# Sharing the first weight strip's low-part subtraction between GpSimd and VectorE in the projection-and-selection stage, with the `lo_ready` counts rebased

A Trainium2 kernel in raw Bass, reviewed for correctness before it was run.

## The reference

~~~python
import jax, jax.numpy as jnp
from jax import lax
import numpy as np
D_MODEL = 1024
BATCH = 1
SEQ = 1024
DEPTH = 2
HEAD_DIM = 64
N_HEADS = D_MODEL // HEAD_DIM
N_HEADS_A = N_HEADS // 2
N_HEADS_B = N_HEADS - N_HEADS_A
N_HEADS_C = N_HEADS
IDX_HEADS = 16
IDX_DIM = 64
TOPK_MAX = 256
DIL_PATTERNS = ((128, 1), (512, 4), (2048, 16))
Q_BLOCK = 128
D_FF = 2816
CONV_WIDTH = 3
P_DIM = 256
ROPE_THETA = 10000.0
EPS = 1e-6
N_EVEN = (DEPTH + 1) // 2
N_ODD = DEPTH // 2
EVEN_SPLITS = (N_HEADS_A * HEAD_DIM,) * 3 + (N_HEADS_A,) + (N_HEADS_B * HEAD_DIM,) * 3 + (IDX_HEADS * IDX_DIM, IDX_DIM, IDX_HEADS)
WIN_EVEN = int(sum(EVEN_SPLITS))
WIN_ODD = 3 * N_HEADS_C * HEAD_DIM
kernel_name = "fox_dsa_dilated_hybrid_trunk"
def rmsnorm(x, g):
    xf = x.astype(jnp.float32)
    y = xf * lax.rsqrt(jnp.mean(xf * xf, axis=-1, keepdims=True) + EPS)
    return (y * g.astype(jnp.float32)).astype(x.dtype)
def rope(x, pos):
    half = x.shape[-1] // 2
    inv_freq = ROPE_THETA ** (-jnp.arange(half, dtype=jnp.float32) / half)
    ang = pos.astype(jnp.float32)[:, None] * inv_freq[None, :]
    cos = jnp.cos(ang)[None, :, None, :]
    sin = jnp.sin(ang)[None, :, None, :]
    xf = x.astype(jnp.float32)
    x1, x2 = xf[..., :half], xf[..., half:]
    return jnp.concatenate([x1 * cos - x2 * sin, x2 * cos + x1 * sin], axis=-1).astype(x.dtype)
def fox_attention(q, k, v, log_f):
    B, S, H, D = q.shape
    scale = D ** -0.5
    c = jnp.cumsum(log_f, axis=1).transpose(0, 2, 1)
    kpos = jnp.arange(S)
    def block(i):
        t0 = i * Q_BLOCK
        qb = lax.dynamic_slice_in_dim(q, t0, Q_BLOCK, axis=1)
        cb = lax.dynamic_slice_in_dim(c, t0, Q_BLOCK, axis=2)
        s = jnp.einsum('bqhd,bkhd->bhqk', qb, k, preferred_element_type=jnp.float32) * scale
        s = s + cb[..., :, None] - c[..., None, :]
        qpos = t0 + jnp.arange(Q_BLOCK)
        causal = kpos[None, :] <= qpos[:, None]
        prob = jax.nn.softmax(jnp.where(causal[None, None], s, -jnp.inf), axis=-1)
        return jnp.einsum('bhqk,bkhd->bqhd', prob.astype(v.dtype), v)
    out = lax.map(block, jnp.arange(S // Q_BLOCK))
    return out.transpose(1, 0, 2, 3, 4).reshape(B, S, H, D)
def dsa_attention(q, k, v, q_idx, k_idx, w_idx, topk):
    B, S, H, D = q.shape
    scale = D ** -0.5
    kpos = jnp.arange(S)
    gather = jax.vmap(lambda arr, idx: arr[idx])
    def block(i):
        t0 = i * Q_BLOCK
        qpos = t0 + jnp.arange(Q_BLOCK)
        qi = lax.dynamic_slice_in_dim(q_idx, t0, Q_BLOCK, axis=1)
        wi = lax.dynamic_slice_in_dim(w_idx, t0, Q_BLOCK, axis=1).astype(jnp.float32)
        qb = lax.dynamic_slice_in_dim(q, t0, Q_BLOCK, axis=1)
        logits = jnp.einsum('bqhd,bkd->bqhk', qi, k_idx, preferred_element_type=jnp.float32)
        score = jnp.einsum('bqh,bqhk->bqk', wi, jax.nn.relu(logits))
        visible = kpos[None, :] <= qpos[:, None]
        score = jnp.where(visible[None], score, -jnp.inf)
        _, sel = lax.top_k(score, topk)
        valid = sel <= qpos[None, :, None]
        ks = gather(k, sel)
        vs = gather(v, sel)
        s = jnp.einsum('bqhd,bqkhd->bhqk', qb, ks, preferred_element_type=jnp.float32) * scale
        s = jnp.where(valid[:, None], s, -jnp.inf)
        prob = jax.nn.softmax(s, axis=-1)
        return jnp.einsum('bhqk,bqkhd->bqhd', prob.astype(v.dtype), vs)
    out = lax.map(block, jnp.arange(S // Q_BLOCK))
    return out.transpose(1, 0, 2, 3, 4).reshape(B, S, H, D)
def dilated_window(q, k, v, window, dil):
    B, S, H, D = q.shape
    span = window // dil
    unit = dil * Q_BLOCK
    s_pad = -(-S // unit) * unit
    n_chunk = s_pad // unit
    scale = D ** -0.5
    def to_sub(x):
        x = jnp.pad(x, ((0, 0), (0, s_pad - S), (0, 0), (0, 0)))
        x = x.reshape(B, s_pad // dil, dil, H, D).transpose(0, 2, 1, 3, 4)
        return x.reshape(B, dil, n_chunk, Q_BLOCK, H, D)
    def with_prev(x):
        prev = jnp.pad(x, ((0, 0), (0, 0), (1, 0), (0, 0), (0, 0), (0, 0)))[:, :, :-1]
        return jnp.concatenate([prev, x], axis=3)
    qs = to_sub(q)
    kk = with_prev(to_sub(k))
    vv = with_prev(to_sub(v))
    s = jnp.einsum('brcqhd,brckhd->brchqk', qs, kk, preferred_element_type=jnp.float32) * scale
    qi = jnp.arange(Q_BLOCK)[:, None]
    kj = jnp.arange(2 * Q_BLOCK)[None, :]
    dist = qi + Q_BLOCK - kj
    band = (dist >= 0) & (dist <= span)
    before_start = (jnp.arange(n_chunk) == 0)[:, None, None] & (kj < Q_BLOCK)[None]
    mask = band[None] & ~before_start
    s = jnp.where(mask[None, None, :, None], s, -jnp.inf)
    m = jnp.max(s, axis=-1, keepdims=True)
    e = jnp.exp(s - m)
    den = jnp.sum(e, axis=-1)
    o = jnp.einsum('brchqk,brckhd->brcqhd', e, vv.astype(jnp.float32)) / den.transpose(0, 1, 2, 4, 3)[..., None]
    lse = (m[..., 0] + jnp.log(den)).transpose(0, 1, 2, 4, 3)
    o = o.reshape(B, dil, s_pad // dil, H, D).transpose(0, 2, 1, 3, 4).reshape(B, s_pad, H, D)[:, :S]
    lse = lse.reshape(B, dil, s_pad // dil, H).transpose(0, 2, 1, 3).reshape(B, s_pad, H)[:, :S]
    return o, lse
def dilated_attention(q, k, v):
    outs, lses = [], []
    for window, dil in DIL_PATTERNS:
        o, lse = dilated_window(q, k, v, window, dil)
        outs.append(o)
        lses.append(lse)
    alpha = jax.nn.softmax(jnp.stack(lses, axis=0), axis=0)
    return jnp.einsum('pbsh,pbshd->bshd', alpha, jnp.stack(outs, axis=0)).astype(q.dtype)
def even_mixer(h, w_in, b_f, qn_a, kn_a, qn_b, kn_b, w_out):
    B, S, _ = h.shape
    pos = jnp.arange(S)
    topk = min(TOPK_MAX, S // 4)
    proj = h @ w_in
    cuts = [int(c) for c in np.cumsum(EVEN_SPLITS)[:-1]]
    qa, ka, va, fa, qb, kb, vb, qi, ki, wi = jnp.split(proj, cuts, axis=-1)
    heads = lambda t, n: t.reshape(B, S, n, HEAD_DIM)
    qa = rmsnorm(heads(qa, N_HEADS_A), qn_a)
    ka = rmsnorm(heads(ka, N_HEADS_A), kn_a)
    log_f = jax.nn.log_sigmoid(fa.astype(jnp.float32) + b_f.astype(jnp.float32))
    out_a = fox_attention(qa, ka, heads(va, N_HEADS_A), log_f)
    qb = rope(rmsnorm(heads(qb, N_HEADS_B), qn_b), pos)
    kb = rope(rmsnorm(heads(kb, N_HEADS_B), kn_b), pos)
    qi = rope(qi.reshape(B, S, IDX_HEADS, IDX_DIM), pos) * (IDX_DIM ** -0.5)
    ki = rope(ki[:, :, None, :], pos)[:, :, 0, :]
    wi = wi * (IDX_HEADS ** -0.5)
    out_b = dsa_attention(qb, kb, heads(vb, N_HEADS_B), qi, ki, wi, topk)
    merged = jnp.concatenate([out_a.reshape(B, S, -1), out_b.reshape(B, S, -1)], axis=-1)
    return merged @ w_out
def odd_mixer(h, w_in, qn_c, kn_c, w_out):
    B, S, _ = h.shape
    pos = jnp.arange(S)
    q, k, v = jnp.split(h @ w_in, 3, axis=-1)
    q = rope(rmsnorm(q.reshape(B, S, N_HEADS_C, HEAD_DIM), qn_c), pos)
    k = rope(rmsnorm(k.reshape(B, S, N_HEADS_C, HEAD_DIM), kn_c), pos)
    v = v.reshape(B, S, N_HEADS_C, HEAD_DIM)
    return dilated_attention(q, k, v).reshape(B, S, -1) @ w_out
def causal_dwconv(x, w, b):
    c = x.shape[-1]
    y = lax.conv_general_dilated(x, w[:, None, :].astype(x.dtype), window_strides=(1,),
                                 padding=[(CONV_WIDTH - 1, 0)],
                                 dimension_numbers=('NWC', 'WIO', 'NWC'),
                                 feature_group_count=c)
    return y + b
def conv_ffn(h, w_gate, w_up, conv_w, conv_b, w_down):
    g = causal_dwconv(h @ w_gate, conv_w, conv_b)
    return (jax.nn.gelu(g) * (h @ w_up)) @ w_down
def setup_inputs(seed: int = 0) -> dict:
    key = jax.random.key(seed)
    ks = jax.random.split(key, 24)
    f32 = jnp.float32
    nrm = lambda k, shape, sc: jax.random.normal(k, shape, f32) * sc
    gain = lambda k, shape: 1.0 + 0.05 * jax.random.normal(k, shape, f32)
    return {
        "x": nrm(ks[0], (BATCH, SEQ, D_MODEL), 1.0),
        "p": nrm(ks[1], (DEPTH, BATCH, SEQ, P_DIM), 1.0),
        "norm_mix": gain(ks[2], (DEPTH, D_MODEL)),
        "w_in_even": nrm(ks[3], (N_EVEN, D_MODEL, WIN_EVEN), D_MODEL ** -0.5),
        "b_forget": 3.0 + 0.5 * jax.random.normal(ks[4], (N_EVEN, N_HEADS_A), f32),
        "q_norm_a": gain(ks[5], (N_EVEN, HEAD_DIM)),
        "k_norm_a": gain(ks[6], (N_EVEN, HEAD_DIM)),
        "q_norm_b": gain(ks[7], (N_EVEN, HEAD_DIM)),
        "k_norm_b": gain(ks[8], (N_EVEN, HEAD_DIM)),
        "w_in_odd": nrm(ks[9], (N_ODD, D_MODEL, WIN_ODD), D_MODEL ** -0.5),
        "q_norm_c": gain(ks[10], (N_ODD, HEAD_DIM)),
        "k_norm_c": gain(ks[11], (N_ODD, HEAD_DIM)),
        "w_out": nrm(ks[12], (DEPTH, D_MODEL, D_MODEL), 0.5 * D_MODEL ** -0.5),
        "norm_ffn": gain(ks[13], (DEPTH, D_MODEL)),
        "w_gate": nrm(ks[14], (DEPTH, D_MODEL, D_FF), D_MODEL ** -0.5),
        "w_up": nrm(ks[15], (DEPTH, D_MODEL, D_FF), D_MODEL ** -0.5),
        "conv_w": nrm(ks[16], (DEPTH, CONV_WIDTH, D_FF), CONV_WIDTH ** -0.5),
        "conv_b": nrm(ks[17], (DEPTH, D_FF), 0.02),
        "w_down": nrm(ks[18], (DEPTH, D_FF, D_MODEL), 0.5 * D_FF ** -0.5),
        "norm_ple": gain(ks[19], (DEPTH, D_MODEL)),
        "w_ple_gate": nrm(ks[20], (DEPTH, D_MODEL, D_MODEL), D_MODEL ** -0.5),
        "w_ple_proj": nrm(ks[21], (DEPTH, P_DIM, D_MODEL), 0.5 * P_DIM ** -0.5),
    }
def reference(x, p, norm_mix, w_in_even, b_forget, q_norm_a, k_norm_a, q_norm_b, k_norm_b,
              w_in_odd, q_norm_c, k_norm_c, w_out, norm_ffn, w_gate, w_up, conv_w, conv_b,
              w_down, norm_ple, w_ple_gate, w_ple_proj):
    for i in range(DEPTH):
        h = rmsnorm(x, norm_mix[i])
        j = i // 2
        if i % 2 == 0:
            x = x + even_mixer(h, w_in_even[j], b_forget[j], q_norm_a[j], k_norm_a[j],
                               q_norm_b[j], k_norm_b[j], w_out[i])
        else:
            x = x + odd_mixer(h, w_in_odd[j], q_norm_c[j], k_norm_c[j], w_out[i])
        h = rmsnorm(x, norm_ffn[i])
        x = x + conv_ffn(h, w_gate[i], w_up[i], conv_w[i], conv_b[i], w_down[i])
        gate = jax.nn.sigmoid(rmsnorm(x, norm_ple[i]) @ w_ple_gate[i])
        x = x + gate * (p[i] @ w_ple_proj[i])
    return x
_drawn_inputs = setup_inputs
def setup_inputs(seed=0):
    import zlib
    import numpy as np
    out = dict(_drawn_inputs(seed))
    spreads = {}
    factors = {'norm_mix': 4.154,
     'q_norm_a': 8.0,
     'k_norm_a': 8.0,
     'q_norm_b': 8.0,
     'k_norm_b': 8.0,
     'q_norm_c': 8.0,
     'k_norm_c': 8.0,
     'conv_b': 6.852,
     'norm_ple': 8.0}
    for name, (base, spread) in spreads.items():
        noise = np.random.default_rng([zlib.crc32(name.encode()), seed]).standard_normal(out[name].shape)
        drawn = base * np.exp(spread * noise) if base else spread * noise
        out[name] = __import__('jax').numpy.asarray(drawn.astype(out[name].dtype))
    for name, factor in factors.items():
        out[name] = (out[name] * factor).astype(out[name].dtype)
    return out
~~~

## The kernel before

This version passed the check below.

Parts that the change does not touch are left out, as marked.

~~~python
from collections import namedtuple
from contextlib import ExitStack
import numpy as np
import concourse.bass as bass
from concourse import mybir
ALU = mybir.AluOpType
ACT = mybir.ActivationFunctionType
AX_X = mybir.AxisListType.X
F32 = mybir.dt.float32
F32R = mybir.dt.float32r
BF16 = mybir.dt.bfloat16
I32 = mybir.dt.int32
P = 128
D = 1024
SEQ = 1024
NT = SEQ // P
KD = D // P
HD = 64
FF = 2816
NFB = FF // P
PD = 256
IDXH = 16
TOPK = 256
TSEL = TOPK // P
EPS = 1e-6
NEG = -1e30
DIL = ((128, 1), (512, 4), (2048, 16))
SCALE = HD ** -0.5
QA, KA, QB, KB_, QI = (512 * n for n in range(5))
PROJW = 3072
F_AT, KI_AT, WI_AT = 0, 8, 72
TAILW = 88
INDEX_SRC = [3080, 3592]
HEADS_SRC = [0, 512, 1544, 2056, 1024, 2568]
ODD_VALUES = (4, 5)
def host_tables():
# ... lines 37 to 47 left out
    fold = np.concatenate([np.tile(np.eye(HD), (2, 1)), np.zeros((P, HD))], 1)
# ... lines 49 to 57 left out
class Stage:
# ... lines 59 to 66 left out
    def sb(self, name, shape, dt=F32):
        return self.ctx.enter_context(self.nc.sbuf_tensor(f"{self.name}_{name}", shape, dt))
    def ps(self, name, shape, dt=F32):
        return self.ctx.enter_context(self.nc.psum_tensor(f"{self.name}_{name}", shape, dt))
    def sem(self, name):
        self.used.append(self.nc.alloc_semaphore(f"{self.name}_{name}"))
# ... lines 73 to 79 left out
class Feed:
# ... lines 81 to 132 left out
    def rest(self, dve, t):
        for h in range(2):
            dve.wait_ge(self.rounded, 2 * t + h + 1)
            dve.tensor_tensor(self.lo[self.part(t, h)], self.banks[t % 2][h].rearrange("p (k n) -> p k n", n=P),
                              self.hi[self.part(t, h)].bitcast(F32), ALU.subtract).then_inc(self.rested, 1)
    def ready(self, pe, t):
        pe.wait_ge(self.rested, 2 * (t + 1))
def index_projection_stage(nc, name, x, x_src, square, square_src, gain, hi, lo, strips, tails, proj, at, tail, rope):
    S = len(strips)
    CH = 4
    kc = KD // CH
    TW = 96
    half = SEQ // 2
    HALF = HD // 2
    ident = square[:, 0, :]
    with Stage(nc, name) as st:
# ... lines 149 to 170 left out
        def _(sp):
            def load(n):
                s, c = n // CH, n % CH
                if n >= 2:
                    sp.wait_ge(lo_ready, n - 1)
                sp.dma_start(raw[:, n % 2, :, :], strips[s][c * kc * P:(c + 1) * kc * P, :]
                             .rearrange("(k p) n -> p k n", p=P)).then_inc(raw_in[n % 2], 16)
# ... lines 178 to 207 left out
        def _(act):
            def split(n):
                act.wait_ge(raw_in[n % 2], 16 * (n // 2 + 1))
                act.activation(w_hi[:, n // CH, n % CH * kc:(n % CH + 1) * kc, :], raw[:, n % 2, :, :], ACT.Copy).then_inc(hi_ready, 1)
            def square(t):
                act.wait_ge(x_in[t], 16)
# ... lines 214 to 246 left out
        def _(pool):
            def low(n):
                pool.wait_ge(hi_ready, n + 1)
                part = (slice(None), n // CH, slice(n % CH * kc, (n % CH + 1) * kc), slice(0, 512))
                pool.tensor_tensor(w_lo[part], raw[:, n % 2, :, :], w_hi[part].bitcast(F32), ALU.subtract).then_inc(lo_ready, 1)
            feed.prepare(pool)
            feed.root(pool, 0)
# ... lines 254 to 265 left out
        def _(dve):
# ... lines 267 to 270 left out
            def rotate(u):
# ... lines 272 to 284 left out
                dve.tensor_tensor(o[:, :, 0, :], a[:, :, 0, :], o[:, :, 0, :], ALU.add).then_inc(copied, 1)
                dve.tensor_tensor(o[:, :, 1, :], a[:, :, 1, :], o[:, :, 1, :], ALU.subtract).then_inc(copied, 1)
            scale(0)
            scale(1)
# ... lines 289 to 291 left out
            for u in range(NT * S):
# ... lines 293 to 298 left out
                if u == 6:
                    dve.wait_ge(tail_hi, 1)
                    dve.tensor_tensor(wt_lo[:, :, 0:TAILW], raw_t[:, :, 0:TAILW], wt_hi[:, :, 0:TAILW].bitcast(F32), ALU.subtract).then_inc(tail_lo, 1)
            key = tail[:, :, KI_AT:KI_AT + HD].rearrange("p t (i d) -> p t i d", i=2)
            part = feed.xn[:, 0, 0:NT * HD].rearrange("p (t i d) -> p t i d", i=2, d=HALF)
# ... lines 304 to 310 left out
            dve.tensor_tensor(key[:, :, 0, :], key[:, :, 0, :], part[:, :, 0, :], ALU.add).then_inc(key_step, 1)
            dve.tensor_tensor(key[:, :, 1, :], key[:, :, 1, :], part[:, :, 1, :], ALU.subtract).then_inc(key_step, 1)
        @block.tensor
        def _(pe):
# ... lines 315 to 317 left out
            for u in range(NT * S):
# ... lines 319 to 323 left out
                for k in range(KD):
                    if t == 0 and k % kc == 0:
                        pe.wait_ge(lo_ready, CH * s + k // kc + 1)
                    mm = mm3(pe, acc[:, u % 4, :], hi[:, k, t * P:(t + 1) * P], lo[:, k, t * P:(t + 1) * P],
                             w_hi[:, s, k, :], w_lo[:, s, k, :], k == 0, k == KD - 1)
# ... lines 329 to 346 left out
def projection_stage(nc, name, x, gain, hi, lo, ident, strips, proj, vsplit, stats):
    S = len(strips)
    QK = S - 2
    CH = 4
    kc = KD // CH
    G = 512 // HD
    with Stage(nc, name) as st:
# ... lines 354 to 369 left out
        NQK = NT * QK
        @block.sync
        def _(sp):
            def load(n):
                s, c = n // CH, n % CH
                if n >= 2:
                    sp.wait_ge(lo_ready, n - 1)
                sp.dma_start(raw[:, n % 2, :, :], strips[s][c * kc * P:(c + 1) * kc * P, :]
                             .rearrange("(k p) n -> p k n", p=P)).then_inc(raw_in[n % 2], 16)
# ... lines 379 to 397 left out
        def _(act):
            def split(n):
                s, c = n // CH, n % CH
                act.wait_ge(raw_in[n % 2], 16 * (n // 2 + 1))
                if s >= 2:
                    act.wait_ge(filled, NT * (s - 1))
                act.activation(w_hi[:, s % 2, c * kc:(c + 1) * kc, :], raw[:, n % 2, :, :], ACT.Copy).then_inc(hi_ready, 1)
            feed.square(act, 0)
            feed.square(act, 1)
# ... lines 407 to 437 left out
        def _(pool):
            def low(n):
                s, c = n // CH, n % CH
                pool.wait_ge(hi_ready, n + 1)
                part = (slice(None), s % 2, slice(c * kc, (c + 1) * kc), slice(0, 512))
                pool.tensor_tensor(w_lo[part], raw[:, n % 2, :, :], w_hi[part].bitcast(F32), ALU.subtract).then_inc(lo_ready, 1)
            def heads_rstd(s):
                part = stats[:, :, s * G:(s + 1) * G]
# ... lines 446 to 466 left out
        def _(dve):
# ... lines 468 to 472 left out
            for u in range(NT * S):
# ... lines 474 to 481 left out
                else:
                    v = u - NQK
                    dve.wait_ge(rounded, v + 1)
                    dve.tensor_tensor(vout[:, t % 2, :, 1, :], acc[:, u % 4, :].rearrange("p (h d) -> p h d", d=HD),
                                      vout[:, t % 2, :, 0, :].bitcast(F32), ALU.subtract).then_inc(rest_done, 1)
                if s == 0 and t + 2 < NT:
                    if t + 3 < NT:
# ... lines 489 to 491 left out
        def _(pe):
            feed.turn(pe, 0)
            feed.turn(pe, 1)
            for u in range(NT * S):
# ... lines 496 to 503 left out
                for k in range(KD):
                    if t == 0 and k % kc == 0:
                        pe.wait_ge(lo_ready, CH * s + k // kc + 1)
                    mm = mm3(pe, acc[:, u % 4, :], hi[:, k, t * P:(t + 1) * P], lo[:, k, t * P:(t + 1) * P],
                             w_hi[:, s % 2, k, :], w_lo[:, s % 2, k, :], k == 0, k == KD - 1)
# ... lines 509 to 511 left out
def output_stage(nc, name, merged, hi, lo, ident, w, x, x_src=None):
    S = 2
    CH = 4
    kc = KD // CH
    with Stage(nc, name) as st:
# ... lines 517 to 527 left out
        def _(sp):
            def load(n):
                s, c = n // CH, n % CH
                if n >= 2:
                    sp.wait_ge(lo_ready, n - 1)
                sp.dma_start(raw[:, n % 2, :, :], w[c * kc * P:(c + 1) * kc * P, s * 512:(s + 1) * 512]
                             .rearrange("(k p) n -> p k n", p=P)).then_inc(raw_in[n % 2], 16)
# ... lines 535 to 541 left out
        def _(act):
            def split(n):
                s, c = n // CH, n % CH
                act.wait_ge(raw_in[n % 2], 16 * (n // 2 + 1))
                act.activation(w_hi[:, s, c * kc:(c + 1) * kc, :], raw[:, n % 2, :, :], ACT.Copy).then_inc(hi_ready, 1)
            feed.round(act, 0)
            feed.round(act, 1)
# ... lines 549 to 555 left out
        def _(pool):
            for n in range(S * CH):
                s, c = n // CH, n % CH
                pool.wait_ge(hi_ready, n + 1)
                part = (slice(None), s, slice(c * kc, (c + 1) * kc), slice(0, 512))
                pool.tensor_tensor(w_lo[part], raw[:, n % 2, :, :], w_hi[part].bitcast(F32), ALU.subtract).then_inc(lo_ready, 1)
        @block.vector
        def _(dve):
# ... lines 564 to 575 left out
        def _(pe):
            feed.turn(pe, 0)
            feed.turn(pe, 1)
            for u in range(NT * S):
# ... lines 580 to 584 left out
                for k in range(KD):
                    if t == 0 and k % kc == 0:
                        pe.wait_ge(lo_ready, CH * s + k // kc + 1)
                    mm = mm3(pe, acc[:, u % 4, :], hi[:, k, t * P:(t + 1) * P], lo[:, k, t * P:(t + 1) * P],
                             w_hi[:, s, k, :], w_lo[:, s, k, :], k == 0, k == KD - 1)
# ... lines 590 to 592 left out
def ple_stage(nc, name, x, gain, ident, p_in, w_gate, w_proj):
    KP = PD // P
    KA_ = KD + KP
    CH = KA_ // 2
    SLOTS = 6
    UNITS = [(s, 4 * g + i) for g in range(2) for s in range(2) for i in range(4)]
    TURN_AFTER = {0: 2, 1: 3, 3: 4, 5: 5, 6: 6, 7: 7}
    P_TURN_AFTER = {2: 2, 4: 3}
    with Stage(nc, name) as st:
# ... lines 602 to 620 left out
        U = len(UNITS)
        @block.sync
        def _(sp):
            def load(n):
                s, c = n // CH, n % CH
                if n >= 2:
                    sp.wait_ge(lo_ready, n - 1)
                w, at = (w_gate, 2 * c) if c < KD // 2 else (w_proj, 2 * c - KD)
                sp.dma_start(raw[:, n % 2, :, :], w[at * P:(at + 2) * P, s * 512:(s + 1) * 512]
# ... lines 630 to 642 left out
        def _(act):
            def split(n):
                s, c = n // CH, n % CH
                act.wait_ge(raw_in[n % 2], 16 * (n // 2 + 1))
                act.activation(w_hi[:, s, 2 * c:2 * c + 2, :], raw[:, n % 2, :, :], ACT.Copy).then_inc(hi_ready, 1)
            def p_round(j):
                act.wait_ge(p_turned, j + 1)
# ... lines 650 to 682 left out
        def _(pool):
            def low(n):
                s, c = n // CH, n % CH
                pool.wait_ge(hi_ready, n + 1)
                part = w_hi[:, s, 2 * c:2 * c + 2, :]
                pool.tensor_tensor(w_lo[:, s, 2 * c:2 * c + 2, :], raw[:, n % 2, :, :], part.bitcast(F32), ALU.subtract).then_inc(lo_ready, 1)
            feed.prepare(pool)
            feed.root(pool, 0)
# ... lines 691 to 702 left out
        def _(dve):
            def p_rest(j):
# ... lines 705 to 707 left out
                dve.tensor_tensor(p_lo[part].rearrange("p k (t n) -> p t k n", n=P), bank.rearrange("p (t k n) -> p t k n", t=2, k=KP),
                                  p_hi[part].rearrange("p k (t n) -> p t k n", n=P).bitcast(F32), ALU.subtract).then_inc(p_rested, 1)
            feed.scale(dve, 0)
            feed.scale(dve, 1)
# ... lines 712 to 730 left out
        def _(pe):
# ... lines 732 to 744 left out
            for i, (s, t) in enumerate(UNITS):
# ... lines 746 to 749 left out
                for k in range(KD):
                    if t == 0 and k % 2 == 0:
                        pe.wait_ge(lo_ready, CH * s + k // 2 + 1)
                    mm3(pe, ps_g[:, i % 2, :], hi[:, k, tok], lo[:, k, tok], w_hi[:, s, k, :], w_lo[:, s, k, :], k == 0, k == KD - 1)
                if t == 0:
                    pe.wait_ge(lo_ready, CH * (s + 1))
                pe.wait_ge(p_rested, t // 2 + 1 if t >= 4 else 2)
                for k in range(KP):
# ... lines 758 to 769 left out
FOX_ORDER = Order(
# ... lines 771 to 788 left out
ROPE_ORDER = Order(
# ... lines 790 to 808 left out
def attention_stage(nc, name, proj, vsplit, q_at, k_at, v_at, nh, rope, q_gain, k_gain, rstd, q_grp, k_grp,
                    masks, decay, merged, m_at, ident, fold, causal, mask_load=None):
    FOX = decay is not None
    order = FOX_ORDER if FOX else ROPE_ORDER
    ROWS, ITEMS = order.rows, order.items
    KEYS = (4, 8)
    AT = [{t: sum(s + 1 for s in rows[:i]) * P for i, t in enumerate(rows)} for rows in ROWS]
    FIRST = [it for it in ITEMS if it[0] in "qkc"]
    ROUNDED = [it for it in ITEMS if it[0] != "f"]
    DRAINED = [it for it in ITEMS if it[0] != "c"]
    N, N0, R, M, M0 = len(ITEMS), len(FIRST), len(ROUNDED), len(DRAINED), 4
    LAST_IN_BANK = [max(n for n in range(N) if n % 3 == b) for b in range(3)]
    TURNED_BEFORE = [max(DRAINED.index((c, half)) for c in "qk" for half in range(g + 1)) for g in range(2)]
    EXPS_BEFORE = ((-1, -1, 0, 0), (2, 4, 5, 6))
    AHEAD = [(g, i) for it in ITEMS for ahead, g, i in order.logits.get(it, ()) if ahead]
    BACK = [(g, k) for it in ITEMS for back, g, k in order.values.get(it, ()) if back]
    with Stage(nc, name) as st:
# ... lines 826 to 862 left out
        LOOP = nh // 2 - 1
# ... lines 864 to 1014 left out
        def _(dve):
            def rest_turn(item, b, bank):
                kind, half = item
                cols = slice(half * 512, half * 512 + 512)
                if kind == "q":
                    dve.tensor_tensor(q2[HD:P, b, cols], ring[HD:P, bank, :], q2[HD:P, b, cols].bitcast(F32), ALU.subtract).then_inc(drained, 1)
                else:
                    dve.tensor_tensor(kl[:, b, cols], ring[:, bank, :], kh[:, b, cols].bitcast(F32), ALU.subtract).then_inc(drained, 1)
            def rest_p(item, bank):
                _, g, k = item
                c = max(k - 4 * g, 0) * P
                slot = (4 * g + k) % 4
                dve.tensor_tensor(pt_lo[:, slot, c:512], ring[:, bank, c:512], pt_hi[:, slot, c:512].bitcast(F32),
                                  ALU.subtract).then_inc(drained, 1)
            def normalise(h, b, g, bank):
                dve.reciprocal(rden[:, g, :], den[:, b, g, :]).then_inc(rden_ready, 1)
# ... lines 1031 to 1191 left out
SELW = sel_at(NT)
NSEL = NT - TSEL
class FirstStrip:
# ... lines 1195 to 1213 left out
    def split(self, act, c):
        act.wait_ge(self.raw_in[c], 16)
        act.activation(self.w_hi[:, c * self.kc:(c + 1) * self.kc, :], self.raw[:, c, :, :], ACT.Copy).then_inc(self.hi_ready, 1)
def indexer_stage(nc, name, proj, tail, score, ident, first):
    T0 = TSEL
    QW = NSEL * P
    with Stage(nc, name) as st:
# ... lines 1221 to 1233 left out
        LOOP = IDXH // 2 - 1
        SC = HD ** -0.5 * IDXH ** -0.5
# ... lines 1236 to 1244 left out
        def _(sp):
# ... lines 1246 to 1253 left out
            for c in range(4):
                first.load(sp, c)
            with sp.Fori(0, LOOP) as j:
                for b in range(2):
                    sp.wait_ge(turned, 4 * j + (2 * b + 4))
# ... lines 1259 to 1285 left out
        def _(dve):
            def lo_part(h, b, n):
                lo_t, hi_t = halves[n]
                dve.wait_ge(hi_done, h * 2 + (3 + n))
                dve.tensor_tensor(q2[HD:P, b, lo_t * P:hi_t * P], ps_t[0:HD, n, 0:(hi_t - lo_t) * P],
                                  q2[0:HD, b, lo_t * P:hi_t * P].bitcast(F32), ALU.subtract).then_inc(lo_done, 1)
            def body(h, b, more):
                for t in range(T0, NT):
# ... lines 1294 to 1302 left out
            for n in range(2):
                dve.wait_ge(hi_done, n + 1)
                dve.tensor_tensor(kl[0:HD, n * 512:(n + 1) * 512], ps_t[0:HD, n, :],
                                  kh[0:HD, n * 512:(n + 1) * 512].bitcast(F32), ALU.subtract).then_inc(lo_done, 1)
            dve.tensor_scalar(wi[:], tail[:, :, WI_AT:WI_AT + IDXH], SC, None, ALU.mult).then_inc(zeroed, 1)
            dve.wait_ge(zeroed, 2)
# ... lines 1309 to 1344 left out
def project_select_stage(nc, name, hi, lo, strips, proj, vsplit, room, stats, score, mask, tail, square, decay, first):
    S = len(strips)
    QK = S - 2
    G = 512 // HD
    NB = 4
    CH = 4
    kc = KD // CH
    NH = 8
    junk, above, eq = (room[:, n * SEQ:(n + 1) * SEQ] for n in range(3))
    hits = room[:, 0:SELW // 2].bitcast(BF16)
    with Stage(nc, name) as st:
        raw = first.raw
        w_hi = [first.w_hi, st.sb("w_hi", [P, KD, 512], F32R)]
        w_lo = [first.w_lo, st.sb("w_lo", [P, KD, 512], F32R)]
        out = st.sb("out", [P, 2, 512])
        vout = st.sb("vout", [P, 2, G, 2, HD], F32R)
        square_out = st.sb("square_out", [P, NB, G, HD])
        half = st.sb("half", [P, NT, G])
        f, a, lf, before = (st.sb(n, [P, NT, NH]) for n in ("f", "a", "lf", "before"))
        bias, bits, seen = first.bias, first.bits, first.seen
        thr, cand, ok = (st.sb(n, [P, NSEL], I32) for n in ("thr", "cand", "ok"))
        cnt, sign, level, want, tmp = (st.sb(n, [P, NSEL]) for n in ("cnt", "sign", "level", "want", "tmp"))
        zeros = st.sb("zeros", [P, 1])
        acc = st.ps("acc", [P, NB, 512])
        ps_d = st.ps("d", [P, NT, NH])
        raw_in, hi_ready, lo_ready, const_in = first.raw_in, first.hi_ready, first.lo_ready, first.const_in
        stored = [st.sem(f"stored{b}") for b in range(2)]
        vstored = [st.sem(f"vstored{b}") for b in range(2)]
        filled, copied, taken, rest_done, rstd_step, half_ready = (
            st.sem(n) for n in ("filled", "copied", "taken", "rest_done", "rstd_step", "half_ready"))
        gate_ready, log_step, sums_ready, sums_done, step = (
            st.sem(n) for n in ("gate_ready", "log_step", "sums_ready", "sums_done", "step"))
        block = st.block()
        tiles = [(t, slice(sel_at(t), sel_at(t + 1)), t - TSEL) for t in range(TSEL, NT)]
        causal = mask[:, P:2 * P]
        def strip_loop(engine, body):
            with engine.Fori(0, QK // 2) as i:
                for b in range(2):
                    body(2 * i + b, b)
            for s in range(QK, S):
                body(s, s % 2)
        @block.sync
        def _(sp):
            def load(s, c):
                sp.wait_ge(lo_ready, CH * (s - 1) + c + 1)
                sp.dma_start(raw[:, c, :, :], strips[s][c * kc * P:(c + 1) * kc * P, :]
                             .rearrange("(k p) n -> p k n", p=P)).then_inc(raw_in[c], 16)
            for b in range(2):
                sp.sem_inc(stored[b], 16)
            for s in range(S):
                for t in range(NT):
                    if s + 1 < S and t % 2 == 0:
                        load(s + 1, t // 2)
                    rows = slice(t * P, (t + 1) * P)
                    if s < QK:
                        sp.wait_ge(copied, NT * s + t + 1)
                        sp.dma_start(proj[rows, s * 512:(s + 1) * 512], out[:, t % 2, :]).then_inc(stored[t % 2], 16)
                    else:
                        sp.wait_ge(rest_done, NT * (s - QK) + t + 1)
                        sp.dma_start(vsplit[rows, (s - QK) * 1024:(s - QK + 1) * 1024],
                                     vout[:, t % 2, :, :, :].bitcast(F32).rearrange("p h i d -> p (h i d)")).then_inc(vstored[t % 2], 16)
            for b in range(2):
                sp.wait_ge(stored[b], 16 * (NT // 2) * QK + 16)
                sp.wait_ge(vstored[b], 16 * (NT // 2) * (S - QK))
        @block.scalar
        def _(act):
            def split(s, b, c):
                act.wait_ge(raw_in[c], s * 16 + 16)
                if not isinstance(s, int) or s >= 2:
                    act.wait_ge(filled, NT * (s - 1) + 1)
                act.activation(w_hi[b][:, c * kc:(c + 1) * kc, :], raw[:, c, :, :], ACT.Copy).then_inc(hi_ready, 1)
            def head_unit(s, t):
                act.wait_ge(filled, NT * s + t + 1)
                act.wait_ge(stored[t % 2], (s * (NT // 2) + (t // 2 + 1)) * 16)
                act.activation(out[:, t % 2, :], acc[:, t % NB, :], ACT.Copy).then_inc(copied, 1)
# ... lines 1420 to 1423 left out
            def value_unit(s, t):
                v = NT * (s - QK) + t
                act.wait_ge(filled, NT * s + t + 1)
                if v < 2:
                    act.wait_ge(stored[t % 2], 16 * (NT // 2) * QK + 16)
                else:
                    act.wait_ge(rest_done, v - 1)
# ... lines 1431 to 1434 left out
            def body(s, b):
                for t in range(NT):
                    if t % 2 == 0 and (not isinstance(s, int) or s + 1 < S):
                        split(s + 1, 1 - b, t // 2)
                    if isinstance(s, int) and s >= QK:
                        value_unit(s, t)
                    else:
                        head_unit(s, t)
            act.wait_ge(gate_ready, 1)
            act.activation(a[:], f[:], ACT.Abs).then_inc(log_step, 1)
            act.wait_ge(log_step, 1)
            act.activation(a[:], a[:], ACT.Exp, scale=-1.0).then_inc(log_step, 1)
            act.wait_ge(log_step, 2)
            act.activation(a[:], a[:], ACT.Ln, bias=1.0).then_inc(log_step, 1)
            strip_loop(act, body)
        @block.gpsimd
        def _(pool):
            def low(s, b, c):
                pool.wait_ge(hi_ready, s * CH + (c + 1))
                part = (slice(None), slice(c * kc, (c + 1) * kc), slice(0, 512))
                pool.tensor_tensor(w_lo[b][part], raw[:, c, :, :], w_hi[b][part].bitcast(F32), ALU.subtract).then_inc(lo_ready, 1)
            def rstd(s, t):
                part = stats[:, t:t + 2, s * G:(s + 1) * G]
                pool.wait_ge(taken, s * NT + (t + 2 + NB))
                pool.tensor_scalar(part, part, 1.0 / HD, EPS, ALU.mult, ALU.add).then_inc(rstd_step, 1)
                pool.wait_ge(rstd_step, s * NT + (t + 1))
                pool.tensor_tensor(part, part, half[:, 0:2, :], ALU.pow).then_inc(rstd_step, 1)
            def body(s, b):
                for t in range(NT):
                    if t % 2 == 0 and (not isinstance(s, int) or s + 1 < S):
                        low(s + 1, 1 - b, t // 2)
                    if isinstance(s, int) and s >= QK:
                        pool.wait_ge(taken, NT * s + t + (1 + NB))
                        pool.tensor_tensor(vout[:, t % 2, :, 1, :], out[:, t % 2, :].rearrange("p (h d) -> p h d", d=HD),
                                           vout[:, t % 2, :, 0, :].bitcast(F32), ALU.subtract).then_inc(rest_done, 1)
                    elif t % 2 == 1:
                        rstd(s, t - 1)
            pool.memset(half[:], -0.5).then_inc(half_ready, 1)
            for c in range(CH):
                low(0, 0, c)
            pool.wait_ge(half_ready, 1)
            for s in range(S):
                body(s, s % 2)
        @block.vector
        def _(dve):
            n = [0]
            def link(ins):
                ins.then_inc(step, 1)
                n[0] += 1
                dve.wait_ge(step, n[0])
            def tick(ins):
                ins.then_inc(step, 1)
                n[0] += 1
            dve.wait_ge(const_in, 64)
            dve.tensor_tensor(f[:], tail[:, :, F_AT:F_AT + NH], bias[:].to_broadcast([P, NT, NH]), ALU.add).then_inc(gate_ready, 1)
            link(dve.memset(zeros[:], 0.0))
            link(dve.memset(thr[:], 0))
            for t, cols, i in tiles:
                diag = slice(cols.stop - P, cols.stop)
                w = (t + 1) * P
                link(dve.tensor_tensor(score[:, diag], score[:, diag], causal, ALU.add))
                link(dve.tensor_scalar(junk[:, 0:w], score[:, cols], 0.0, 0.0, ALU.is_ge, ALU.add, accum_out=cnt[:, i:i + 1]))
            link(dve.tensor_scalar(tmp[:], cnt[:], float(TOPK), None, ALU.is_ge))
            link(dve.tensor_scalar(sign[:], tmp[:], 2.0, -1.0, ALU.mult, ALU.add))
            link(dve.tensor_scalar(want[:], seen[:], -1.0, float(2 * TOPK - 1), ALU.mult, ALU.add))
            link(dve.tensor_tensor(want[:], want[:], tmp[:], ALU.mult))
            link(dve.scalar_tensor_tensor(want[:], seen[:], float(TOPK - 1), want[:], ALU.subtract, ALU.add))
            for t, cols, i in tiles:
                diag = slice(cols.stop - P, cols.stop)
                link(dve.tensor_scalar(score[:, cols], score[:, cols], sign[:, i:i + 1], None, ALU.mult))
                link(dve.scalar_tensor_tensor(score[:, diag], causal, 4.0, score[:, diag], ALU.mult, ALU.add))
            dve.wait_ge(log_step, 3)
            link(dve.scalar_tensor_tensor(lf[:], f[:], 0.0, a[:], ALU.min, ALU.subtract))
            link(dve.memset(before[:, 0, :], 0.0))
            for t in range(1, NT):
                link(dve.tensor_tensor(before[:, t, :], before[:, t - 1, :], lf[:, t - 1, :], ALU.add))
            dve.sem_inc(sums_ready, 1)
            for k in range(31):
                bit = bits[:, k:k + 1].to_broadcast([P, NSEL])
                link(dve.tensor_tensor(cand[:], thr[:], bit, ALU.bitwise_or))
                for t, cols, i in tiles:
                    tick(dve.tensor_scalar(hits[:, cols], score[:, cols], cand[:, i:i + 1].bitcast(F32), 0.0,
                                           ALU.is_ge, ALU.add, accum_out=cnt[:, i:i + 1]))
                dve.wait_ge(step, n[0])
                link(dve.tensor_tensor(ok[:], cnt[:], want[:], ALU.is_ge))
                link(dve.tensor_tensor(ok[:], ok[:], bit, ALU.mult))
                link(dve.tensor_tensor(thr[:], thr[:], ok[:], ALU.bitwise_or))
            dve.wait_ge(sums_done, 1)
            tick(dve.tensor_scalar(decay[:], ps_d[:], -1.0 / SCALE, None, ALU.mult))
            link(dve.tensor_tensor(level[:], sign[:], thr[:].bitcast(F32), ALU.mult))
            for t, cols, i in tiles:
                w = (t + 1) * P
                diag = slice(cols.stop - P, cols.stop)
                s, at = score[:, cols], level[:, i:i + 1]
                link(dve.tensor_scalar(s, s, sign[:, i:i + 1], None, ALU.mult))
                link(dve.scalar_tensor_tensor(score[:, diag], causal, 8.0, score[:, diag], ALU.mult, ALU.add))
                tick(dve.tensor_scalar(above[:, 0:w], s, at, 0.0, ALU.is_gt, ALU.add, accum_out=cnt[:, i:i + 1]))
                link(dve.tensor_scalar(eq[:, 0:w], s, at, None, ALU.is_equal))
                link(dve.tensor_scalar(tmp[:, i:i + 1], cnt[:, i:i + 1], -1.0, float(TOPK), ALU.mult, ALU.add))
                link(dve.tensor_tensor_scan(junk[:, 0:w], eq[:, 0:w], zeros[:].to_broadcast([P, w]), 0.0, ALU.add, ALU.add))
                link(dve.scalar_tensor_tensor(junk[:, 0:w], junk[:, 0:w], tmp[:, i:i + 1], eq[:, 0:w], ALU.is_le, ALU.mult))
                link(dve.tensor_tensor(above[:, 0:w], above[:, 0:w], junk[:, 0:w], ALU.add))
                link(dve.tensor_scalar(s, above[:, 0:w], 1.0, -NEG, ALU.subtract, ALU.mult))
        @block.tensor
        def _(pe):
            def body(s, b):
                if isinstance(s, int) and s == QK:
                    pe.wait_ge(sums_ready, 1)
                    flat = lambda z: z[:].rearrange("p t h -> p (t h)")
                    pe.matmul(flat(ps_d), square[:, 1, :], flat(lf), start=True, stop=False)
                    pe.matmul(flat(ps_d), square[:, 2, :], flat(before), start=False, stop=True).then_inc(sums_done, 1)
                for t in range(NT):
                    pe.wait_ge(taken, NT * s + (t + 1))
                    for k in range(KD):
                        if t == 0 and k % kc == 0:
                            pe.wait_ge(lo_ready, s * CH + (k // kc + 1))
                        mm = mm3(pe, acc[:, t % NB, :], hi[:, k, t * P:(t + 1) * P], lo[:, k, t * P:(t + 1) * P],
                                 w_hi[b][:, k, :], w_lo[b][:, k, :], k == 0, k == KD - 1)
                    mm.then_inc(filled, 1)
            pe.sem_inc(taken, NB)
            strip_loop(pe, body)
def ffn_stage(nc, name, x, gain, hi, lo, w_gate, w_up, w_down, conv_w, conv_b, ident):
    NG = NFB // 2
    with Stage(nc, name) as st:
        cw4 = st.sb("cw4", [4 * NFB, P])
        cw = st.sb("cw", [P, 4, 32])
        raw = [st.sb(f"raw_{n}", [P, 2, 1024]) for n in "gud"]
        w_hi = [st.sb(f"w_hi_{n}", [P, 2, 1024], F32R) for n in "gud"]
        w_lo = [st.sb(f"w_lo_{n}", [P, 2, 1024], F32R) for n in "gud"]
        g = st.sb("g", [P, SEQ + P])
        c = st.sb("c", [P, 2, 512])
        act_f = st.sb("act_f", [P, 2, 512])
        a_hi = st.sb("a_hi", [P, 2, SEQ], F32R)
        a_lo = st.sb("a_lo", [P, 2, SEQ], F32R)
        ps_gu = st.ps("gu", [P, 2, 2, 512])
        ps_d = st.ps("d", [P, 4, 512])
        feed = Feed(st, x, hi, lo, [[ps_d[:, 2 * i + h, :] for h in range(2)] for i in range(2)], ident, gain,
                    xn=raw[2], junk=g[:, P:P + D])
        cw_in, cw_t, ready = st.sem("cw_in"), st.sem("cw_t"), st.sem("ready")
        raw_in = [[st.sem(f"raw_in_{n}{b}") for b in range(2)] for n in "gud"]
        w_hi_done, w_lo_done = st.sem("w_hi_done"), st.sem("w_lo_done")
        (gu_done, g_in, base_done, conv1, conv_done, gelu_done, prod_done, hi_done, lo_done, unit_free, down_done,
         added) = (st.sem(n) for n in ("gu_done", "g_in", "base_done", "conv1", "conv_done", "gelu_done", "prod_done",
                                       "hi_done", "lo_done", "unit_free", "down_done", "added"))
        block = st.block()
        @block.sync
        def _(sp):
            def load_gu(blk, b):
                for n, w in enumerate((w_gate, w_up)):
                    sp.dma_start(raw[n][:, b, :].rearrange("p (k n) -> p k n", n=P),
                                 w[:, bass.ds(blk * P, P)].rearrange("(k p) n -> p k n", p=P)).then_inc(raw_in[n][b], 16)
# ... lines 1586 to 1593 left out
            for b in range(2):
                load_down(b, b)
            with sp.Fori(0, NG - 1) as i:
                for b in range(2):
                    sp.wait_ge(w_lo_done, i * 6 + (2 * b + 2))
# ... lines 1599 to 1603 left out
        def _(act):
            def split_gu(grp, b):
                for n in range(2):
                    act.wait_ge(raw_in[n][b], grp * 16 + 16)
                    act.activation(w_hi[n][:, b, :], raw[n][:, b, :], ACT.Copy).then_inc(w_hi_done, 1)
            def split_down(grp):
                for b in range(2):
                    act.wait_ge(raw_in[2][b], grp * 16 + 16)
                    act.activation(w_hi[2][:, b, :], raw[2][:, b, :], ACT.Copy).then_inc(w_hi_done, 1)
            def unit(grp, b, half):
                u = 4 * grp + (2 * b + half)
                cols = slice(half * 512, half * 512 + 512)
                blk = 2 * grp + b
                act.wait_ge(gu_done, u + 1)
# ... lines 1618 to 1664 left out
            split_down(1)
            with act.Fori(0, NG - 2) as i:
                body(i + 1, False)
            body(NG - 1, True)
        @block.gpsimd
        def _(pool):
            def low(k):
                n, b = (k % 2, k // 2) if k < 4 else (2, k - 4)
                pool.wait_ge(w_hi_done, k + 1)
                pool.tensor_tensor(w_lo[n][:, b, :], raw[n][:, b, :], w_hi[n][:, b, :].bitcast(F32), ALU.subtract).then_inc(w_lo_done, 1)
            feed.prepare(pool)
            for t in range(3):
# ... lines 1677 to 1684 left out
        def _(dve):
            def low(grp, k):
                n, b = (k % 2, k // 2) if k < 4 else (2, k - 4)
                dve.wait_ge(w_hi_done, grp * 6 + (k + 1))
                if isinstance(grp, int) and (grp, k) == (1, 0):
                    dve.wait_ge(w_lo_done, 6)
                dve.tensor_tensor(w_lo[n][:, b, :], raw[n][:, b, :], w_hi[n][:, b, :].bitcast(F32), ALU.subtract).then_inc(w_lo_done, 1)
            def unit(grp, b, half):
                u = 4 * grp + (2 * b + half)
# ... lines 1694 to 1704 left out
                dve.wait_ge(hi_done, u + 1)
                dve.tensor_tensor(a_lo[:, b, cols], act_f[:, half, :], a_hi[:, b, cols].bitcast(F32), ALU.subtract).then_inc(lo_done, 1)
            def body(grp, last):
                for b in range(2):
# ... lines 1709 to 1803 left out
def trunk(nc, a, out):
    tiles = lambda ap: ap.rearrange("(t p) c -> p t c", p=P)
    proj = nc.dram_tensor("proj", (SEQ, PROJW), F32, kind="Internal").ap()
    vsplit = nc.dram_tensor("vsplit", (SEQ, 2 * D), F32, kind="Internal").ap()
    Stage.used.clear()
    with Stage(nc, "k") as top:
# ... lines 1810 to 1813 left out
        for layer in range(2):
            L = f"l{layer}"
# ... lines 1816 to 1877 left out
NAMES = ["x", "p", "norm_mix", "w_in_even", "b_forget", "q_norm_a", "k_norm_a", "q_norm_b", "k_norm_b",
         "w_in_odd", "q_norm_c", "k_norm_c", "w_out", "norm_ffn", "w_gate", "w_up", "conv_w", "conv_b",
         "w_down", "norm_ple", "w_ple_gate", "w_ple_proj"]
def kernel(**inputs):
# ... lines 1882 to 1886 left out
    aps = {n[3:]: nc.dram_tensor(n, v.shape, mybir.dt.from_np(v.dtype), kind="ExternalInput").ap() for n, v in arrays.items()}
    out = nc.dram_tensor("out", (1, SEQ, D), F32, kind="ExternalOutput").ap()
# ... lines 1889 to 1892 left out
~~~

## The change

At the start of `project_select_stage` the tensor engine must wait for the low parts of all four chunks of the first weight strip, which GpSimd alone used to compute. The change leaves chunks 0 and 2 on GpSimd and gives chunks 1 and 3 to VectorE, which signals them on a new semaphore, `first_lo`. The PE's waits on `lo_ready` from strip 1 on and SP's from strip 2 on are lowered by two, and the strip-1 loads get waits of their own. The first two strips of the tensor engine's loop are peeled so that strip 0 can wait on both semaphores with constant values.

~~~diff
--- before.py
+++ after.py
@@ -1371,10 +1371,10 @@
         stored = [st.sem(f"stored{b}") for b in range(2)]
         vstored = [st.sem(f"vstored{b}") for b in range(2)]
         filled, copied, taken, rest_done, rstd_step, half_ready = (
             st.sem(n) for n in ("filled", "copied", "taken", "rest_done", "rstd_step", "half_ready"))
-        gate_ready, log_step, sums_ready, sums_done, step = (
-            st.sem(n) for n in ("gate_ready", "log_step", "sums_ready", "sums_done", "step"))
+        gate_ready, log_step, sums_ready, sums_done, step, first_lo = (
+            st.sem(n) for n in ("gate_ready", "log_step", "sums_ready", "sums_done", "step", "first_lo"))
         block = st.block()
         tiles = [(t, slice(sel_at(t), sel_at(t + 1)), t - TSEL) for t in range(TSEL, NT)]
         causal = mask[:, P:2 * P]
         def strip_loop(engine, body):
@@ -1385,9 +1385,12 @@
                 body(s, s % 2)
         @block.sync
         def _(sp):
             def load(s, c):
-                sp.wait_ge(lo_ready, CH * (s - 1) + c + 1)
+                if s == 1:
+                    sp.wait_ge(first_lo if c % 2 else lo_ready, c // 2 + 1)
+                else:
+                    sp.wait_ge(lo_ready, CH * (s - 1) + c - 1)
                 sp.dma_start(raw[:, c, :, :], strips[s][c * kc * P:(c + 1) * kc * P, :]
                              .rearrange("(k p) n -> p k n", p=P)).then_inc(raw_in[c], 16)
             for b in range(2):
                 sp.sem_inc(stored[b], 16)
@@ -1469,9 +1472,9 @@
                                            vout[:, t % 2, :, 0, :].bitcast(F32), ALU.subtract).then_inc(rest_done, 1)
                     elif t % 2 == 1:
                         rstd(s, t - 1)
             pool.memset(half[:], -0.5).then_inc(half_ready, 1)
-            for c in range(CH):
+            for c in range(0, CH, 2):
                 low(0, 0, c)
             pool.wait_ge(half_ready, 1)
             for s in range(S):
                 body(s, s % 2)
@@ -1484,8 +1487,13 @@
                 dve.wait_ge(step, n[0])
             def tick(ins):
                 ins.then_inc(step, 1)
                 n[0] += 1
+            for m in range(2):
+                c = 2 * m + 1
+                dve.wait_ge(hi_ready, c + 1)
+                part = (slice(None), slice(c * kc, (c + 1) * kc), slice(0, 512))
+                dve.tensor_tensor(w_lo[0][part], raw[:, c, :, :], w_hi[0][part].bitcast(F32), ALU.subtract).then_inc(first_lo, 1)
             dve.wait_ge(const_in, 64)
             dve.tensor_tensor(f[:], tail[:, :, F_AT:F_AT + NH], bias[:].to_broadcast([P, NT, NH]), ALU.add).then_inc(gate_ready, 1)
             link(dve.memset(zeros[:], 0.0))
             link(dve.memset(thr[:], 0))
@@ -1546,14 +1554,24 @@
                 for t in range(NT):
                     pe.wait_ge(taken, NT * s + (t + 1))
                     for k in range(KD):
                         if t == 0 and k % kc == 0:
-                            pe.wait_ge(lo_ready, s * CH + (k // kc + 1))
+                            c = k // kc
+                            if isinstance(s, int) and s == 0:
+                                pe.wait_ge(first_lo if c % 2 else lo_ready, c // 2 + 1)
+                            else:
+                                pe.wait_ge(lo_ready, s * CH + (c - 1))
                         mm = mm3(pe, acc[:, t % NB, :], hi[:, k, t * P:(t + 1) * P], lo[:, k, t * P:(t + 1) * P],
                                  w_hi[b][:, k, :], w_lo[b][:, k, :], k == 0, k == KD - 1)
                     mm.then_inc(filled, 1)
             pe.sem_inc(taken, NB)
-            strip_loop(pe, body)
+            for b in range(2):
+                body(b, b)
+            with pe.Fori(0, QK // 2 - 1) as i:
+                for b in range(2):
+                    body(2 * i + (b + 2), b)
+            for s in range(QK, S):
+                body(s, s % 2)
 def ffn_stage(nc, name, x, gain, hi, lo, w_gate, w_up, w_down, conv_w, conv_b, ident):
     NG = NFB // 2
     with Stage(nc, name) as st:
         cw4 = st.sb("cw4", [4 * NFB, P])
~~~

## The check

The check is the build for the chip, then a run in the instruction-level simulator with its race detector on. The run must end, and the outputs must be finite and agree with the reference within bounds. The ways it can end:

A. it passes
B. a data race: two accesses to the same memory (SBUF, PSUM or DRAM) that nothing orders, a PSUM bank conflict among them
C. a semaphore race: a wait that different increments can meet, or an increment or clear that is not ordered with a wait and can change what the wait sees
D. deadlock or hang: instructions wait on each other for ever, whether the build finds the cycle, the simulator stops, or the run times out
E. NaN or inf turns up in an output or on the way
F. wrong values: finite, but they differ from the reference by more than the check allows
G. a read of memory that was never written or still holds another tile's data, or an access out of bounds
H. the build refuses the kernel: no space, an operand or instruction that the hardware rules do not allow, or a check of the builder such as low-precision accumulation
I. the chip stops the program with an error

## The review, before the run

**Counts on `lo_ready`.** GpSimd now gives 2 increments for strip 0, from `for c in range(0, CH, 2)`, and 4 for each later strip. After chunk c of strip s≥1 the value is 2 + 4(s−1) + c + 1 = 4s + c − 1.
- The PE waits for `s * CH + (c - 1)`. That is 3..6 for s=1, 7..10 for s=2, and 19..22 for s=5, which is also the final total.
- SP refills slot c with strip s≥2 after `CH * (s - 1) + c - 1`, which is chunk c of strip s−1.
- For s=1, SP waits `lo_ready` 1 and 2 for chunks 0 and 2, and `first_lo` 1 and 2 for chunks 1 and 3. These match the producers' order.
- Only GpSimd increments `lo_ready` in this stage and only VectorE increments `first_lo`, so no wait can be met by another engine's increment.

**`hi_ready`.** VectorE waits for 2 and 4, GpSimd for 1 and 3. The first strip's splits each give one increment on ACT. The old GpSimd code relied on the same numbering. The wait also orders VectorE after the DMA into `raw`, because ACT waited on `raw_in[c]` before it split.

**Reuse of `raw`.** `load(1, c)` overwrites what VectorE read for odd c only after `first_lo` reaches `c // 2 + 1`. ACT's read precedes that through `hi_ready`.

**Reuse of `w_hi[0]` and `w_lo[0]`.** ACT's split of strip 2 waits `filled` ≥ NT·1 + 1 = 9. The PE reaches that only after strip 0, where it waited on `first_lo` 1 and 2. VectorE's reads of `w_hi[0]` and writes of `w_lo[0]` are therefore ordered before ACT's rewrite. GpSimd's rewrite of `w_lo[0]` follows through `hi_ready`. The two engines' strip-0 writes cover disjoint k ranges.

**The peeled loop.** There are six strips, S=6 and QK=4. The PE runs `body(0, 0)`, `body(1, 1)`, then `Fori(0, 1)` giving s=2,3, then s=4,5. Each strip runs once with buffer s % 2. The `sums_ready` branch at s == QK is still in the constant tail. ACT keeps its two-trip `strip_loop`; SP and GpSimd were already unrolled, so engine loops need not match. `taken` and `filled` use the same s as before.

**Deadlock.** VectorE's new work depends only on the first strip's splits and comes before its `const_in` wait. Nothing earlier in the chain waits for VectorE. ACT's first wait, `gate_ready`, is merely a little later. SP's `load(1, 1)` and `load(1, 3)` need only those two subtractions.

**`step` counting.** The new instructions increment `first_lo` and leave `n[0]` alone, so `link` and `tick` counts stay exact.

**Operands and numerics.** Shapes are [P, kc, 512] on all three operands. Both SBUF inputs start at partition 0, so the Vector engine's different-quadrant hazard in the Trainium skill ("VectorE: DVE Perf Modes") does not arise. The same fp32 subtraction into F32R already runs on VectorE in `ffn_stage`. No SBUF or PSUM is added, and the PSUM traffic order is unchanged.

**Least trusted place.** It is the wait `pe.wait_ge(lo_ready, s * CH + (c - 1))`, inside a loop of a single trip. The value is 7 or more, so the builder should accept it. One more semaphore is also allocated, and the allocator's code is not shown. A stage using about sixteen of its own is unlikely to exhaust the semaphores.

Chances: A 93%, B 2%, C 1%, D 1%, E 0.3%, F 0.7%, G 0.3%, H 1.5%, I 0.2%.

Forecast: A.

## The result

The version passed the check. It also gave the right result on a Trainium2 chip.

## An earlier try

An earlier version of this change failed with a semaphore race:

~~~text
SemaphoreRace: Pool (I-3179) increments semaphore 105:l0w_lo_ready from 2 to 4 and is not ordered after SP (I-1904)'s wait for it >= 1, which can be met by Pool (I-3174) (incremented it to 1) and also by this update: on hardware the wait may pass after either.
~~~

From that version to this one:

~~~diff
--- before.py
+++ after.py
@@ -1380,19 +1380,22 @@
         def strip_loop(engine, body):
             with engine.Fori(0, QK // 2) as i:
                 for b in range(2):
                     body(2 * i + b, b)
             for s in range(QK, S):
                 body(s, s % 2)
         @block.sync
         def _(sp):
             def load(s, c):
-                sp.wait_ge(lo_ready, CH * (s - 1) + c + 1)
+                if s == 1:
+                    sp.wait_ge(first_lo if c % 2 else lo_ready, c // 2 + 1)
+                else:
+                    sp.wait_ge(lo_ready, CH * (s - 1) + c - 1)
                 sp.dma_start(raw[:, c, :, :], strips[s][c * kc * P:(c + 1) * kc * P, :]
                              .rearrange("(k p) n -> p k n", p=P)).then_inc(raw_in[c], 16)
             for b in range(2):
                 sp.sem_inc(stored[b], 16)
             for s in range(S):
                 for t in range(NT):
                     if s + 1 < S and t % 2 == 0:
                         load(s + 1, t // 2)
                     rows = slice(t * P, (t + 1) * P)
@@ -1467,20 +1470,18 @@
                         pool.wait_ge(taken, NT * s + t + (1 + NB))
                         pool.tensor_tensor(vout[:, t % 2, :, 1, :], out[:, t % 2, :].rearrange("p (h d) -> p h d", d=HD),
                                            vout[:, t % 2, :, 0, :].bitcast(F32), ALU.subtract).then_inc(rest_done, 1)
                     elif t % 2 == 1:
                         rstd(s, t - 1)
             pool.memset(half[:], -0.5).then_inc(half_ready, 1)
             for c in range(0, CH, 2):
                 low(0, 0, c)
             pool.wait_ge(half_ready, 1)
-            pool.wait_ge(first_lo, 2)
-            pool.sem_inc(lo_ready, 2)
             for s in range(S):
                 body(s, s % 2)
         @block.vector
         def _(dve):
             n = [0]
             def link(ins):
                 ins.then_inc(step, 1)
                 n[0] += 1
                 dve.wait_ge(step, n[0])
@@ -1552,19 +1553,19 @@
                     pe.matmul(flat(ps_d), square[:, 2, :], flat(before), start=False, stop=True).then_inc(sums_done, 1)
                 for t in range(NT):
                     pe.wait_ge(taken, NT * s + (t + 1))
                     for k in range(KD):
                         if t == 0 and k % kc == 0:
                             c = k // kc
                             if isinstance(s, int) and s == 0:
                                 pe.wait_ge(first_lo if c % 2 else lo_ready, c // 2 + 1)
                             else:
-                                pe.wait_ge(lo_ready, s * CH + (c + 1))
+                                pe.wait_ge(lo_ready, s * CH + (c - 1))
                         mm = mm3(pe, acc[:, t % NB, :], hi[:, k, t * P:(t + 1) * P], lo[:, k, t * P:(t + 1) * P],
                                  w_hi[b][:, k, :], w_lo[b][:, k, :], k == 0, k == KD - 1)
                     mm.then_inc(filled, 1)
             pe.sem_inc(taken, NB)
             for b in range(2):
                 body(b, b)
             with pe.Fori(0, QK // 2 - 1) as i:
                 for b in range(2):
                     body(2 * i + (b + 2), b)
~~~

## Which parts matter

Each of these was run through the same check:

- the change without its part at lines 1389 to 1389 (from `sp.wait_ge(lo_ready, CH * (s - 1) + c + 1)`) of the kernel before: passed the check
- the change without its part at lines 1550 to 1550 (from `pe.wait_ge(lo_ready, s * CH + (k // kc + 1))`) of the kernel before: failed with a data race ("RaceCondition: Single-core race (core 0) / READ(l0w_w_lo) without proper synchronization with prior op WRITE(l0w_w_lo) which is DVE instruction #242, but this READ is only synchronized with DVE instructions through #241. / Prior Instruction I-3317 : DVE TensorTensor wait:S[l0w_hi_ready]>=2 out=[dt.float32r@l0w_w_lo_set+1024:[[4096, 128], [1, 1024]]] in=[dt.float32@l0w_raw_set+1024:[[4096, 128], [1, 1024]], dt.float32@l0w_w_hi_set+1024:[[4096, 128], [1, 1024]]] op=AluOpType.subtract  update:S[l0in_first_lo]++1")

## Why

**The counts are exact.** GpSimd now makes two `lo_ready` increments for strip 0, from `for c in range(0, CH, 2)`, and four for each later strip. After chunk c of strip s≥1 the value is 4s + c − 1, and the total over six strips is 22. The PE waits for `s * CH + (c - 1)`, which is 3 to 6 at s=1 and 19 to 22 at s=5. For strip 0 it alternates between `lo_ready` 1, `first_lo` 1, `lo_ready` 2 and `first_lo` 2.

**The strip-0 wait on `first_lo` is what orders VectorE's writes before the matmuls.** With the old PE wait put back, the run failed with a data race on `l0w_w_lo`. The writer was the DVE subtraction at offset 1024, which is chunk 1 (kc=2, 512 columns each). For that chunk the old line waits for `lo_ready` 2, a value GpSimd reaches by finishing chunk 2, so it says nothing about VectorE. The old numbers would also hang the PE at strip 0's chunk 2: they want `lo_ready` 3 there, and GpSimd's third increment, from `low(1, 1, 0)`, needs `filled` 1 first through ACT's split. Over the whole stage they want 24, where only 22 come. The race was reported first, and that hang was not run.

**The peel is needed for that choice.** Inside the old two-trip `Fori`, s is not an int, so a first trip there would take the `else` branch. Strip 0 would then wait for −1, 0, 1 and 2, which is too little (not run). `body(2 * i + (b + 2), b)` keeps strip s on buffer s % 2.

**Every `lo_ready` and `first_lo` increment in this stage sits on the instruction that did the work.** The earlier try kept the old totals by adding `pool.wait_ge(first_lo, 2)` and `pool.sem_inc(lo_ready, 2)`. The detector refused it: the step from 2 to 4 can meet SP's wait for ≥ 1 as well as the step to 1 can. That wait is the one in `load(1, 0)`, the only SP load whose value is 1.

All those increments were issued by Pool. The bridge waited for VectorE and for the memset, but not for GpSimd's own `low(0, 0, 0)`. The Trainium skill ("PSUM — Partial Sum Buffer") says that a sequencer-only instruction waits only for dispatch of earlier work, not for its completion. By that rule `load(1, 0)` could overwrite `raw[:, 0]` while GpSimd still reads it. The present version drops the bridge, gives the strip-1 loads their own waits and lowers the later `lo_ready` waits by two.

**Reuse of `raw`.** The new SP waits are right, but the run without them passed, so most of that rewrite is not what holds the kernel together. In code order SP meets `sp.wait_ge(copied, NT * s + t + 1)` for t=1 before `load(1, 1)` at t=2. `copied` 2 needs `filled` 2, and the PE fills only after `first_lo` 2. The odd slots are therefore already free. For `load(1, 0)` the old and new values are both 1. For later strips the old values are two larger: they are later than needed, but all at most 20, and the run that kept them passed.

**Reuse of buffer 0.** ACT's split of strip 2 waits for `filled` 9, which lies after all of strip 0 on the PE and so after both `first_lo` waits. GpSimd's rewrite of `w_lo[0]` follows through `hi_ready`.

**Not settled.** No run removed the peel alone, or VectorE's `hi_ready` waits. No timing is shown.

## On a chip

The chip run gave the right result, but it does not prove that every engine timing is covered; that rests on the waits in the code and on the race detector. Whether the split saves time is not shown. The Trainium skill ("SBUF — State Buffer") says a VectorE instruction with two SBUF inputs contends with a GpSimd instruction that reads SBUF, so the two halves may partly take turns.

## The review in hindsight

The forecast was right. The deciding step was the count 4s + c − 1 set against the PE's waits, together with `first_lo` 1 and 2 ordering VectorE's `w_lo[0]` writes. The run without the PE part confirms the `first_lo` half of that step; the count for later strips rests on the code and on the pass.

Two arguments were weaker than they looked. "Only GpSimd increments `lo_ready` … so no wait can be met by another engine's increment" is not enough to exclude a semaphore race. In the earlier try every increment named in the message was also Pool's, and it still failed. The review should have checked that each `lo_ready` increment is attached by `.then_inc` to the subtraction itself, as it is in `low`.

"SP's `load(1, 1)` and `load(1, 3)` need only those two subtractions" is also inexact. Both loads stand behind earlier `copied` waits on SP, and those already imply `first_lo` 2. That is why restoring the old load waits left those two slots safe. The place named least trusted caused no trouble.

## What to carry to other kernels

When part of one engine's work moves to another, give the new producer its own semaphore and recount every wait on the old one, because an old value may now be met by a different chunk. Do not patch the old total with a standalone increment that has not waited for its engine's own earlier work: even from the same engine it can meet an earlier wait before that work has completed. Keep each increment on the instruction that does the work or on a later compute instruction of the same engine, or behind a wait or an explicit drain that covers that work. Before calling a reuse wait essential, look for an earlier wait in the same queue that already implies it.
